# A change to a kernel

A Trainium2 kernel in raw Bass. Each change is traced through the code before it is run; then its result is given, and at the end why.

## The inputs

From the reference program:

~~~python
D_MODEL = 1024
BATCH = 1
SEQ = 256
DEPTH = 2
MEM_LEN = 256
MLA_HEADS = 8
MLA_NOPE_DIM = 64
MLA_ROPE_DIM = 32
MLA_V_DIM = 64
Q_LORA_RANK = 384
KV_LORA_RANK = 256
ROPE_THETA = 10000.0
DIL_HEADS = 8
DIL_HEAD_DIM = 64
DIL_PATTERNS = ((128, 1), (512, 4), (2048, 16))
N_BUCKETS = 32
MAX_DISTANCE = 2048
X_HEADS = 4
X_HEAD_DIM = D_MODEL // X_HEADS
D_FF = 4 * D_MODEL
Q_BLOCK = 128
EPS = 1e-6
MLA_WIDTH = MLA_HEADS * MLA_V_DIM
DIL_WIDTH = DIL_HEADS * DIL_HEAD_DIM
MIX_WIDTH = MLA_WIDTH + DIL_WIDTH
MLA_QK_DIM = MLA_NOPE_DIM + MLA_ROPE_DIM
IN_WIDTH = Q_LORA_RANK + KV_LORA_RANK + MLA_ROPE_DIM + 3 * DIL_WIDTH
DEPTH_2 = 1
D_MIX = D_MODEL
HEAD_DIM = 64
SG_WIDTH = D_MIX // 2
SG_GROUPS = SG_WIDTH // HEAD_DIM
SG_CHUNK = 128
NSA_WIDTH = D_MIX - SG_WIDTH
NSA_HEADS = NSA_WIDTH // HEAD_DIM
NSA_KV_HEADS = 2
NSA_GROUP = NSA_HEADS // NSA_KV_HEADS
KV_WIDTH = NSA_KV_HEADS * HEAD_DIM
N_BRANCH = 3
CMP_BLOCK = 32
CMP_STRIDE = 16
CMP_HIDDEN = 256
SLC_BLOCK = 64
def setup_inputs(seed=0):
    out = dict(first_inputs(seed))
    for name, value in second_inputs(seed + 1).items():
        if name != "x":
            out[name + "_2"] = value
    return out
def setup_inputs(seed=0):
    import zlib
    import numpy as np
    out = dict(_drawn_inputs(seed))
    spreads = {}
    factors = {'norm_mix_g_2': 2.695,
     'sg_ln_g_2': 8.0,
     'sg_ln_b_2': 8.0,
     'sg_b_2': 2.82,
     'q_norm_g_2': 8.0,
     'k_norm_g_2': 8.0,
     'cmp_b1_2': 8.0,
     'cmp_b2_2': 8.0,
     'mix_out_g_2': 3.217,
     'norm_mem_g_2': 8.0,
     'mem_kv_norm_g_2': 8.0,
     'mem_q_norm_g_2': 8.0,
     'mem_k_norm_g_2': 8.0,
     'norm_ffn_g_2': 7.173}
    for name, (base, spread) in spreads.items():
        noise = np.random.default_rng([zlib.crc32(name.encode()), seed]).standard_normal(out[name].shape)
        drawn = base * np.exp(spread * noise) if base else spread * noise
        out[name] = __import__('jax').numpy.asarray(drawn.astype(out[name].dtype))
    for name, factor in factors.items():
        out[name] = (out[name] * factor).astype(out[name].dtype)
    return out
~~~

## The kernel

This version passes the check below. Parts that the changes do not touch are left out, as marked.

~~~python
from contextlib import ExitStack
import numpy as np
import concourse.bass as bass
from concourse import mybir
F32 = mybir.dt.float32
F32R = mybir.dt.float32r
I32 = mybir.dt.int32
ALU = mybir.AluOpType
ACT = mybir.ActivationFunctionType
AX = mybir.AxisListType
P = 128
T = 256
# ... lines 13 to 16 left out
DEPTH = 2
# ... lines 18 to 79 left out
GELU_A, GELU_B = 0.044715, (2 / np.pi) ** 0.5
PER = {
    "slab_used": 64, "stat_mm": 7, "kpe_mm": 1, "scores": 16, "p_turned": 16, "pv": 16, "o_turned": 8,
    "first_bank": 5,
# ... lines 84 to 90 stand in the diff
CREDIT = ["slab_lo", "root", "a_evac", "up_scaled", "x_new"]
TE_ORDER = (
    [("pair", 0), ("stat", 0), ("slab", 2), ("slab", 3), ("slab", 4), ("slab", 5), ("stat", 1),
     ("slab", 6), ("kpe", 0), ("slab", 7)] + [("scores", u) for u in range(4)] + [("slab", 8), ("slab", 9),
# ... lines 95 to 100 left out
    + [("slab", s) for s in range(20, 24)] + [("stat", 2), ("pair", 24), ("stat", 3), ("slab", 26),
# ... lines 102 to 104 left out
     ("stat", 4), ("pair", 32), ("stat", 5)]
    + [("slab", s) for s in range(34, 64)] + [("stat", 6)])
WARM = {("pair", 0): ("z0", 4), ("turn", 0): ("turn0", 1), ("pv", 0): ("o0", 1), ("pv", 7): ("xv0", 2), ("pair", 24): ("xq0", 3),
        ("pair", 32): ("up0", 3), }
WARM_2 = {("pair", 0): ("y0", 4), ("hs", 1): ("hs1", 2), ("cht", 0): ("cht0", 3), ("slab", 9): ("gates", 10), ("slab", 10): ("kc", 4),
# ... lines 110 to 112 left out
TE_ORDER_2 = (
    [("pair", 0), ("stat", 0), ("slab", 2), ("slab", 3), ("slab", 4), ("hs", 0), ("sgw", 0), ("sgw", 1),
# ... lines 115 to 124 left out
    + [("slab", s) for s in range(19, 23)] + [("pair", 23), ("stat", 1), ("hs", 6), ("hs", 7)]
    + [("scores", u) for u in range(12, 16)] + [("turn", 12), ("turn", 13), ("pv", 12), ("turn", 14), ("pv", 13),
     ("turn", 15), ("pv", 14), ("pv", 15)] + [("ot", 4), ("ot", 5)]
    + [("slab", 25), ("slab", 26), ("pair", 27), ("stat", 2)] + [("slab", s) for s in range(29, 51)]
# ... lines 129 to 157 left out
def bank_uses_2():
    uses = []
    for kind, n in TE_ORDER_2:
        if kind == "slab":
            uses += slab_banks_2(n)
        elif kind == "pair":
# ... lines 164 to 174 left out
        elif kind == "mem":
            uses.append((f"mem{n}", "act_lo", 10 + 2 * n))
        else:
            signal = {"stat": "root", "sgw": "sgw_evac", "hs": "hs_root", "vturn": "vblk", "cht": "ch_evac",
# ... lines 179 to 185 left out
ONCE = [
# ... lines 187 to 191 left out
    "ch_lo", "kc_evac", "neg_rstd", "g_poly", "g_out", "ln_center", "ln_done", "vblk", "c_biased", "c_ready",
# ... lines 193 to 195 left out
def slab_banks(s):
    if s < 3:
        return [(f"z{s}", "z_evac", s + 1)]
    if s < 7:
        return [(f"z{s}", "z_evac", s + 2)]
    if s < 9:
        return [(f"z{s}", "v_evac", 2 * (s - 6))]
    if s < 11:
        return [(f"uq{b}", "z_evac", 9 + b) for b in (2 * (s - 9), 2 * (s - 9) + 1)]
    if s == 11:
        return [("uk0", "z_evac", 14), ("uk1", "z_evac", 16), ("uv0", "v_evac", 5), ("uv1", "v_evac", 6)]
    for first, name, signal, done in ((12, "xk", "xkv_evac", 1), (16, "xv", "xkv_evac", 5), (20, "mix", "a_evac", 1),
                                      (24, "xq", "z_evac", 17), (28, "xo", "a_evac", 5)):
        if s < first + 4:
            return [(f"{name}{s - first}", signal, done + s - first)]
# ... lines 211 to 214 left out
def bank_uses():
    uses = []
    for kind, n in TE_ORDER:
# ... lines 218 to 221 left out
        elif kind == "pair":
            uses += slab_banks(n) + slab_banks(n + 1)
        elif kind == "stat":
            uses.append((f"stat{n}", "root", n + 1))
# ... lines 226 to 252 left out
def build(nc, A, out):
    ctx = ExitStack()
    with ctx:
        def sem(name):
            return ctx.enter_context(nc.semaphore(name))
        def sb(name, shape, dt=F32, on=ctx):
            return on.enter_context(nc.sbuf_tensor(name, shape, dt))
        raw = sb("raw", [P, RAW, SLAB])
# ... lines 261 to 266 stand in the diff
        cst = sb("cst", [P, C_END])
        toep = sb("toep", [P, HEADS, T])
        rope = sb("rope", [P, T])
        rope_q = sb("rope_q", [P, T])
        rope_k = sb("rope_k", [P, T])
        g_all = sb("g_all", [P, DEPTH, G_PITCH])
        g_pre = sb("g_pre", [P, DEPTH + 1, 8])
        g_next = sb("g_next", [P, 8])
        g_cur = sb("g_cur", [P, G_PITCH])
# ... lines 276 to 285 stand in the diff
        qk_dil = sb("qk_dil", [P, KD, T])
        probs = sb("probs", [P, P_RING, 512])
        p_t = sb("p_t", [P, PT_RING, 512])
        early = ExitStack()
        with early:
# ... lines 291 to 305 left out
        sig = {name: sem(name) for name in PER}
        raw_loaded = [sem(f"raw_loaded{r}") for r in range(RAW)]
        i_load = {n: sem("i_" + n) for n in ("cst", "x", "mem", "gains", "pos", "relb", "rows", "skew", "toep", "gains_2",
# ... lines 309 to 321 left out
        once = {name: sem("b2_" + name) for name in ONCE}
        def value(name, layer, n):
            return layer * PER[name] + (n + (PER[name] if name in CREDIT else 0))
# ... lines 325 to 329 left out
        def twice(ap):
            return ap.unsqueeze(1).broadcast_to([ap.shape[0], 2, T])
# ... lines 332 to 426 left out
        def split_lo(dve, layer, s):
# ... lines 428 to 433 left out
            ins.then_inc(sig["slab_lo"], 1)
        USES = bank_uses()
        NU = len(USES)
# ... lines 437 to 441 left out
        def bank(use, layer=0):
            return banks[(INDEX_2 if second(layer) else INDEX)[use] % N_BANKS]
        def open_bank(pe, layer, use):
            n = (INDEX_2 if second(layer) else INDEX)[use] - N_BANKS
            if second(layer) and n >= 0:
                _, name, count = USES_2[n]
                if name in once:
                    pe.wait_ge(once[name], count)
                else:
                    pe.wait_ge(sig[name], value(name, DEPTH, count))
# ... lines 452 to 454 left out
            _, name, count = USES[n % NU]
            pe.wait_ge(sig[name], value(name, layer, count - (PER[name] if n < 0 else 0)))
# ... lines 457 to 464 left out
        def columns_slab(pe, layer, s, o, src_hi, src_lo, ready=None, first=True, last=True):
            pe.wait_ge(sig["slab_lo"], value("slab_lo", layer, s + 1))
# ... lines 467 to 475 left out
        def slab_pair(pe, layer, s, names, ready):
            outs = [open_bank(pe, layer, name) for name in names]
            for n in range(2):
                pe.wait_ge(sig["slab_lo"], value("slab_lo", layer, s + n + 1))
            for k in range(8):
                pe.wait_ge(sig["act_hi"], value("act_hi", layer, ready + k + 1))
                tiles = []
                for n, o in enumerate(outs):
                    wh, wl = w_view(layer, s + n, 256)
                    if second(layer) and s + n == 1:
                        tiles.append((o[:, 0:T], wh[:, k, 0:P], wl[:, k, 0:P], act_hi[:, k], act_lo[:, k], True))
                        for i in range(TI):
                            t = slice(P * i, P * i + P)
                            tiles.append((o[:, T + P * i:T + P * i + P], act_hi[:, k, t], act_lo[:, k, t],
                                          wh[:, k, P:2 * P], wl[:, k, P:2 * P], False))
                    else:
                        for m in range(2):
                            tiles.append((o[:, T * m:T * m + T], wh[:, k, P * m:P * m + P], wl[:, k, P * m:P * m + P],
                                          act_hi[:, k], act_lo[:, k], m == 0))
# ... lines 495 to 500 left out
                pe.wait_ge(sig["act_lo"], value("act_lo", layer, ready + k + 1))
# ... lines 502 to 507 left out
        def half_slab(pe, layer, s, o, src_hi, src_lo, half):
            pe.wait_ge(sig["slab_lo"], value("slab_lo", layer, s + 1))
# ... lines 510 to 519 left out
        def rows_slab(pe, layer, s, o, src_hi, src_lo):
            pe.wait_ge(sig["slab_lo"], value("slab_lo", layer, s + 1))
# ... lines 522 to 535 left out
                return 0, range(4 * u, 4 * u + 4), 1
            return 1, range(2 * u - 4, 2 * u - 2), 2
        def x_unit(u):
            return u % 2, (2 * (u // 2), 2 * (u // 2) + 1)
# ... lines 540 to 545 stand in the diff
            return tile[:, :, :].rearrange("p a b -> p (a b)")
        def v2(name, n):
            return value(name, DEPTH, n)
        k_pairs = k_t[:, 2:6, :]
        out_gain = flat(k_t)[:, 512:1536].rearrange("p (b n) -> p b n", b=2)
# ... lines 551 to 553 left out
        ch_hi, ch_lo = flat(o_hi)[:, 960:1080], flat(o_lo)[:, 960:1080]
        ch_rows = sumsq[0:30, :].rearrange("p (a n) -> p a n", a=2)
        ch_x, ch_y, ch_z = rope[:, 0:120], rope_q[:, 0:120], rope_k[:, 0:120]
# ... lines 557 to 578 left out
        def _(sp):
# ... lines 580 to 586 left out
            def load(layer, s):
                sp.wait_ge(sig["slab_lo"], value("slab_lo", layer, s - RAW + 1))
# ... lines 589 to 595 left out
            for s in range(59):
                sp.wait_ge(sig["slab_lo"], v2("slab_lo", s - RAW + 1))
# ... lines 598 to 613 left out
        def _(pool):
            def add_squares(layer, norm):
                for j in range(1, 3):
                    pool.wait_ge(sig["square"], value("square", layer, 4 * norm + j + 1))
                    pool.tensor_tensor(sumsq[:, :], sumsq[:, :], sq_next[:, :], ALU.add)\
                        .then_inc(sig["sumsq"], 1)
            def add_new_squares(layer, norm):
                for j in range(2):
                    pool.wait_ge(sig["square"], value("square", layer, 4 * norm + 2 * j + 2))
# ... lines 623 to 635 left out
            for name, row in (("pre_mix_g", G_PRE_MIX), ("post_mix_g", G_POST_MIX), ("mem_g", G_MEM),
# ... lines 637 to 640 left out
                pool.dma_start(v_mla[row:row + n, 0, 0:2 * P].rearrange("r (l c) -> r l c", l=DEPTH),
                               A[name].rearrange("l (r c) -> r l c", c=P)).then_inc(i_load["gains"], 16)
# ... lines 643 to 652 left out
            for layer in range(DEPTH):
                for norm in range(1, 7):
                    if norm % 2:
                        add_squares(layer, norm)
                    else:
                        add_new_squares(layer, norm)
# ... lines 659 to 673 left out
            for n in range(4):
                if n < TI:
                    pool.wait_ge(once["b_part"], n + 1)
                    pool.wait_ge(sig["o_evac"], v2("o_evac", n + 1))
                else:
                    pool.wait_ge(sig["o_evac"], v2("o_evac", n + 1))
# ... lines 680 to 684 left out
        def _(act):
# ... lines 686 to 700 left out
            act.activation(root[:, 0:TI], row_sum[:, 0:TI], ACT.Sqrt, scale=1.0 / D, bias=eps)\
                .then_inc(i_stat, 1)
            def scaled_hi(layer, first, src, dst, gain, n=8, src_ready=None, square=None, gains=g_cur, k0=0, k1=None):
                for k in range(k0, n if k1 is None else k1):
# ... lines 705 to 707 left out
                    act.activation(dst[:, k], src[:, k], ACT.Copy, scale=gains[:, gain + k:gain + k + 1])\
                        .then_inc(sig[name], 1)
                    if square is not None and k % 2:
                        if gains is g_cur or gains is g_next:
# ... lines 712 to 715 left out
                    if square in (2, 4, 6) and (gains is g_cur or gains is g_next) and k == 2:
                        act.activation(eps_tile, branch_root, ACT.Square, scale=(8 * EPS) ** 0.5)\
                            .then_inc(sig["eps_sq"], 1)
            def squares(layer, norm, j, src):
                if j >= 2:
                    act.wait_ge(sig["sumsq"], value("sumsq", layer, 2 * norm + j - 1))
                act.activation(halves(sumsq[:, :] if j == 0 else sq_next[:, :]), src, ACT.Square)\
                    .then_inc(sig["square"], 1)
            def root_of(layer, stat, use, width, d=D):
                act.wait_ge(sig["stat_mm"], value("stat_mm", layer, stat + 1))
                act.activation(root[:, 0:width], bank(use, layer)[:, 0:width], ACT.Sqrt, scale=1.0 / d, bias=eps)\
                    .then_inc(sig["root"], 1)
            def branch_root_of(layer, stat):
                act.wait_ge(sig["stat_mm"], value("stat_mm", layer, stat + 1))
                act.activation(branch_root, bank(f"stat{stat}", layer)[:, 0:T], ACT.Sqrt, scale=1.0 / D, bias=eps)\
                    .then_inc(sig["root"], 1)
            def x_root_of(layer, stat, use, width):
                act.wait_ge(sig["stat_mm"], value("stat_mm", layer, stat + 1))
                act.activation(root[:, 0:width], bank(use, layer)[:, 0:width], ACT.Sqrt, scale=1.0 / D)\
                    .then_inc(sig["root"], 1)
            def load_table(func):
                act.activation(small[:, 12:13], eps, func)
            def branch_out(layer, norm, first_slab, first, per_bank=1):
                name = {2: "mix", 4: "xo", 6: "down"}[norm]
                pos = {2: 1, 4: 3, 6: 5}[norm]
# ... lines 741 to 749 left out
            def exps(layer, u, heads, keys, col, src=None, step=1):
                act.wait_ge(sig["neg_max"], value("neg_max", layer, u + 1))
# ... lines 752 to 754 left out
                for h in range(heads):
                    r = w[:, h, :] if src is None else src[:, h, :]
                    c = slice(col + step * h, col + step * h + 1)
                    ins = act.activation(w[:, h, :], r, ACT.Exp, bias=neg_max[:, c], accum_out=row_sum[:, c])
# ... lines 759 to 781 left out
            scaled_hi(0, 0, x_t, act_hi, 0, square=0, gains=g_pre[:, 0, :])
# ... lines 783 to 790 left out
            act.activation(rope[:, :], rope_k[:, :], ACT.Sin).then_inc(i_sin, 1)
            act.wait_ge(i_evac, 8)
            act.wait_ge(i_mem_evac, 4)
            for layer in range(DEPTH):
                act.wait_ge(sig["gains"], value("gains", layer, 1))
                split_hi(act, layer, 3)
                (x_root_of if layer else root_of)(layer, 0, "stat0", T + TI)
                split_hi(act, layer, 4)
                split_hi(act, layer, 5)
                split_hi(act, layer, 6)
# ... lines 801 to 806 stand in the diff
                split_hi(act, layer, 7)
                split_hi(act, layer, 8)
                act.wait_ge(sig["c_norm"], value("c_norm", layer, 2))
                scaled_hi(layer, 0, latents, o_hi, G_Q, n=5)
# ... lines 811 to 814 left out
                for u in range(4):
                    causal_exps(layer, u)
                    if u in (1, 2):
                        b = u - 1
                        act.wait_ge(sig["slab_used"], value("slab_used", layer, 8 + b))
                        for t in range(TI):
                            act.activation(v_dil[:, t, T * b:T * b + T], bank(f"z{7 + b}")[:, T * t:T * t + T],
                                           ACT.Copy, scale=rstd[:, T + t:T + t + 1]).then_inc(sig["v_evac"], 1)
# ... lines 823 to 867 left out
                scaled_hi(layer, 16, x_t, act_hi, G_PRE_X, square=2,
                          src_ready=lambda k: act.wait_ge(sig["x_new"], value("x_new", layer, k + 1)))
# ... lines 870 to 888 left out
                scaled_hi(layer, 24, x_t, act_hi, G_PRE_MLP, square=4,
                          src_ready=lambda k: act.wait_ge(sig["x_new"], value("x_new", layer, 8 + k + 1)))
# ... lines 891 to 897 left out
                act.wait_ge(sig["g_next"], value("g_next", layer, 1))
                scaled_hi(layer, 32, x_t, act_hi, 0, square=6, gains=g_next,
                          src_ready=lambda k: act.wait_ge(sig["x_new"], value("x_new", layer, 16 + k + 1)))
                split_hi(act, layer, 66)
            def head_square(n, src, dst, ready, count):
                act.wait_ge(once[ready], count)
# ... lines 904 to 916 left out
            def gelu_in(b):
                dst = (v_dil if b < 2 else vx)[:, :, 256 * (b % 2):256 * (b % 2) + 256]
                act.wait_ge(sig["slab_used"], v2("slab_used", 12 + b))
                for i in range(TI):
                    ins = act.activation(dst[:, i], bank(f"g{b}", DEPTH)[:, T * i:T * i + T], ACT.Copy,
                                         scale=rstd[:, T + i:T + i + 1])
# ... lines 923 to 979 left out
            act.wait_ge(sig["slab_used"], v2("slab_used", 10))
# ... lines 981 to 1015 left out
            act.wait_ge(sig["slab_used"], v2("slab_used", 15))
# ... lines 1017 to 1035 left out
            for n in range(2):
                act.wait_ge(sig["slab_used"], v2("slab_used", 18 + n))
# ... lines 1038 to 1059 left out
            scaled_hi(DEPTH, 16, x_t, act_hi, N_MEM, square=1, gains=g_2,
# ... lines 1061 to 1075 left out
            scaled_hi(DEPTH, 24, x_t, act_hi, N_FFN, square=2, gains=g_2,
# ... lines 1077 to 1093 left out
        def _(dve):
# ... lines 1095 to 1102 left out
            ang, turns, r = rope, rope_q, rope_k
# ... lines 1104 to 1120 left out
            for b in range(4):
                dve.wait_ge(i_turned, b + 1)
                dve.tensor_copy(x_t[:, 2 * b:2 * b + 2, :], halves(banks[b][:, :])).then_inc(i_evac, 1)
# ... lines 1124 to 1127 left out
            dve.reciprocal(row_inv[:, 0:TI], root[:, 0:TI]).then_inc(i_inv, 1)
# ... lines 1129 to 1132 left out
            def inverse_root(layer, stat, dst, src):
                n = stat + 1 if second(layer) else {0: 1, 1: 2, 3: 3, 5: 4}[stat]
                dve.wait_ge(sig["root"], value("root", layer, stat + 1))
                dve.reciprocal(dst, src).then_inc(sig["rstd"], 1)
                dve.wait_ge(sig["rstd"], value("rstd", layer, n))
            def rest(layer, name, n, src, gain, hi, lo, gains=g_cur):
                hi_name = "act_hi" if name == "act_lo" else "c_hi"
                k = (n - 1) % 8
                dve.wait_ge(sig[hi_name], value(hi_name, layer, n))
                dve.scalar_tensor_tensor(lo[:, k], src[:, k], gains[:, gain + k:gain + k + 1],
                                         hi[:, k].bitcast(F32), ALU.mult, ALU.subtract).then_inc(sig[name], 1)
            def scaled(layer, use, dst, scale, slab=None, cols=None):
# ... lines 1145 to 1147 left out
                dve.scalar_tensor_tensor(dst, halves(b), scale, twice(rstd[:, 0:T]), ALU.mult, ALU.mult)\
                    .then_inc(sig["z_evac"], 1)
            def bias_and_max(layer, u):
# ... lines 1151 to 1164 left out
                dve.tensor_reduce(neg_max[:, c:c + step * (n - 1) + 1:step], dst, AX.X, ALU.max, negate=True)\
                    .then_inc(sig["neg_max"], 1)
# ... lines 1167 to 1171 left out
            def o_out(layer, b, u, col, n):
                dve.wait_ge(sig["probs"], value("probs", layer, u + 1))
                dve.reciprocal(row_inv[:, col:col + n], row_sum[:, col:col + n]).then_inc(sig["rinv"], 1)
# ... lines 1175 to 1183 left out
            def o_rest(layer, b, tile0, i):
                dve.wait_ge(sig["o_hi"], value("o_hi", layer, b + 1))
                t = slice(P * i, P * i + P)
                dve.tensor_tensor(o_lo[:, tile0:tile0 + 4, t], bank(f"ot{b}", layer)[:, :].rearrange(
# ... lines 1188 to 1197 stand in the diff
                    if k < 7:
                        times_root(k + 1)
                    dve.wait_ge(sig["x_part"], value("x_part", layer, 8 * norm + k + 1))
                    dve.scalar_tensor_tensor(x_t[:, k], qk_dil[:, k], g_cur[:, gain + k:gain + k + 1],
                                             x_t[:, k], ALU.mult, ALU.add).then_inc(sig["x_new"], 1)
                    if k:
# ... lines 1204 to 1210 stand in the diff
                for j in range(4):
                    pair = x_t[:, 2 * j:2 * j + 2, :]
                    dve.tensor_tensor(pair, pair, twice(back_scale), ALU.mult).then_inc(sig["x_back"], 1)
                dve.wait_ge(sig["x_back"], value("x_back", layer, 4 * norm + 4))
            def hidden_up(layer, used, split):
                for b in range(17):
                    if b < 16:
# ... lines 1218 to 1220 left out
                        dve.scalar_tensor_tensor(halves(probs[:, b % P_RING, :]), halves(bank(f"up{b}", layer)[:, :]),
                                                 0.0, twice(rstd[:, 0:T]), ALU.max, ALU.mult)\
# ... lines 1223 to 1229 left out
            for k in range(8):
                rest(0, "act_lo", k + 1, x_t, 0, act_hi, act_lo, g_pre[:, 0, :])
# ... lines 1232 to 1242 left out
            dve.wait_ge(i_sin, 1)
            chained(dve.memset(rope[0:64, :], 1.0))
            chained(dve.tensor_scalar(rope_q[:, :], rope[:, :], MLA_SCALE, None, ALU.mult))
            dve.wait_ge(i_evac, 8)
# ... lines 1247 to 1254 stand in the diff
                scaled(layer, "z0", latents[:, 0:2, :], 1.0, 0)
                scaled(layer, "z1", latents[:, 2:4, :], 1.0, 1)
                split_lo(dve, layer, 4)
                dve.wait_ge(i_load["rows"], 16)
# ... lines 1259 to 1261 left out
                dve.tensor_tensor(latents[:, 4, :], bank("z3")[:, 0:T], rstd[:, 0:T], ALU.mult)\
                    .then_inc(sig["z_evac"], 1)
                dve.wait_ge(sig["rope_k"], value("rope_k", layer, 1))
                dve.tensor_tensor(latents[:, 5, :], bank("z3")[:, T:2 * T], rope_k[:, :], ALU.mult)\
                    .then_inc(sig["z_evac"], 1)
                split_lo(dve, layer, 6)
# ... lines 1268 to 1274 stand in the diff
                inverse_root(layer, 1, rstd_c[:, :, :], halves(root[:, 0:2 * T]))
                for n, (a, b) in enumerate(((0, 3), (3, 5))):
                    dve.tensor_tensor(latents[:, a:b, :], latents[:, a:b, :],
                                      rstd_c[:, n, :].unsqueeze(1).broadcast_to([P, b - a, T]), ALU.mult)\
                        .then_inc(sig["c_norm"], 1)
                dve.wait_ge(sig["c_norm"], value("c_norm", layer, 2))
# ... lines 1281 to 1284 left out
                def query_bank(b):
# ... lines 1286 to 1289 left out
                    dve.tensor_tensor(q_t[:, 2 * b:2 * b + 2, :], halves(bank(f"uq{b}")[:, :]), twice(rope_q[:, :]),
                                      ALU.mult).then_inc(sig["z_evac"], 1)
# ... lines 1292 to 1302 left out
                for k in range(4):
                    rest(layer, "act_lo", 8 + k + 1, mem_t, G_MEM, act_hi, act_lo)
# ... lines 1305 to 1307 left out
                for k in range(4, 8):
                    rest(layer, "act_lo", 8 + k + 1, mem_t, G_MEM, act_hi, act_lo)
                for b in range(2):
                    dve.wait_ge(sig["first_bank"], value("first_bank", layer, 3 + b))
                    for half in range(2):
                        src = halves(bank(f"uk{b}")[64 * half:64 * half + 64, :])
                        dst = k_t[0:64, 4 * b:4 * b + 4, :].rearrange("p (m a) t -> p m a t", a=2)[:, :, half, :]
                        dve.tensor_copy(dst, src).then_inc(sig["z_evac"], 1)
# ... lines 1316 to 1347 left out
                inverse_root(layer, 3, rstd[:, 0:T], root[:, 0:T])
                def x_query(b):
                    scaled(layer, f"xq{b}", q_t[:, 2 * b:2 * b + 2, :], X_SCALE, 24 + b)
                def x_max(u):
                    dve.wait_ge(sig["scores"], value("scores", layer, u + 1))
                    c = 32 + 2 * (u - 12)
                    dve.tensor_reduce(neg_max[:, c:c + 2], halves(bank(f"scores{u}")[:, :]), AX.X, ALU.max,
                                      negate=True).then_inc(sig["neg_max"], 1)
# ... lines 1356 to 1376 left out
                back_inverse(layer, 0)
                rescaled(layer, 0)
# ... lines 1379 to 1382 left out
                inverse_root(layer, 5, rstd[:, 0:T], root[:, 0:T])
                hidden_up(layer, 33, 35)
                back_inverse(layer, 1)
                rescaled(layer, 1)
                for s in range(51, 66):
                    split_lo(dve, layer, s)
                dve.tensor_copy(g_next[:, :], g_pre[:, layer + 1, :]).then_inc(sig["g_next"], 1)
                dve.wait_ge(sig["g_next"], value("g_next", layer, 1))
                residual(layer, 6, 2, 8, G_POST_MLP, 32, 0, g_next)
# ... lines 1392 to 1397 left out
            def head_norms(n, targets, width):
                r = head_sq[:, n % 2, 0:width]
                dve.wait_ge(once["hs_root"], n + 1)
                dve.reciprocal(r, r).then_inc(once["hs_rstd"], 1)
# ... lines 1402 to 1408 left out
            def key_value(n):
                dve.wait_ge(sig["slab_used"], v2("slab_used", n + 2))
                b = bank(f"y{n + 1}", DEPTH)
                dve.tensor_tensor(k_t[:, n, :], b[:, 0:T], rstd[:, 0:T], ALU.mult)
                dve.tensor_tensor(v_mla[:, :, P * n:P * n + P], b[:, T:2 * T].rearrange("p (i c) -> p i c", i=TI),
                                  rstd[:, T:T + TI].unsqueeze(2).broadcast_to([P, TI, P]), ALU.mult)\
                    .then_inc(once["y_evac"], 1)
            def queries(n):
                dve.wait_ge(sig["slab_used"], v2("slab_used", n + 4))
                dve.tensor_tensor(q_t[:, 2 * n:2 * n + 2, :], halves(bank(f"y{n + 3}", DEPTH)[:, :]),
                                  twice(rstd[:, 0:T]), ALU.mult).then_inc(once["y_evac"], 1)
            def hidden_rows(kind):
                dve.wait_ge(sig["slab_used"], v2("slab_used", 7 + 2 * kind))
                dve.tensor_copy(ch_rows[:, kind], bank(f"ch{kind}", DEPTH)[0:30, 0:256]).then_inc(once["ch_rows"], 1)
            def hidden(kind):
# ... lines 1424 to 1437 left out
                dve.scalar_tensor_tensor(ch_lo[:, c], z, 0.5, ch_hi[:, c].bitcast(F32), ALU.mult, ALU.subtract)\
                    .then_inc(once["ch_lo"], 1)
# ... lines 1440 to 1455 left out
            def attention_out(b):
# ... lines 1457 to 1459 left out
                dve.wait_ge(sig["probs"], v2("probs", u + 1))
                dve.reciprocal(row_inv[:, c], row_sum[:, c]).then_inc(sig["rinv"], 1)
                dve.wait_ge(sig["rinv"], v2("rinv", b + 1))
                then_next(dve.tensor_tensor(coef[:, n, i], gates[:, i, :, n], row_inv[:, c], ALU.mult))
                dve.wait_ge(sig["pv"], v2("pv", u + 1))
                if b >= 2:
# ... lines 1466 to 1475 stand in the diff
            def rests(b, first, gain):
                for k in (2 * b, 2 * b + 1):
                    rest(DEPTH, "act_lo", first + k + 1, x_t, gain, act_hi, act_lo, gains=g_2)
            split_lo(dve, DEPTH, 3)
            inverse_root(DEPTH, 0, rstd[:, :], root[:, 0:T + TI])
            dve.tensor_scalar(neg_rstd, rstd[:, T:T + TI], -1.0, None, ALU.mult).then_inc(once["neg_rstd"], 1)
            dve.wait_ge(sig["slab_used"], v2("slab_used", 1))
            for v in range(2):
                for odd in range(2):
                    r = slice(64 * v, 64 * v + 64)
                    ins = dve.tensor_tensor(k_t[64 * odd:64 * odd + 64, 2 + v:5 + v:2, 0:T - odd],
                                            halves(bank("y0", DEPTH)[r, :])[:, :, odd:T],
                                            rstd[r, odd:T].unsqueeze(1).broadcast_to([64, 2, T - odd]), ALU.mult)
# ... lines 1489 to 1503 left out
            dve.reciprocal(mem_stat[:, 2:4], mem_stat[:, 0:2]).then_inc(once["mem_inv"], 1)
# ... lines 1505 to 1526 left out
            dve.wait_ge(sig["slab_used"], v2("slab_used", 11))
# ... lines 1528 to 1541 left out
            then_next(dve.reciprocal(flat_gates, flat_gates))
# ... lines 1543 to 1547 left out
            turned_out(DEPTH, 2)
            split_lo(dve, DEPTH, 15)
            gelu_poly(1)
            attention_out(0)
            turned_out(DEPTH, 4)
# ... lines 1553 to 1560 stand in the diff
            dve.tensor_tensor(v_dil[:, :, :], v_dil[:, :, :], ln_stat[:, 0:2].unsqueeze(2).broadcast_to([P, TI, 512]),
                              ALU.add).then_inc(once["ln_center"], 1)
            attention_out(1)
            gelu_poly(2)
# ... lines 1565 to 1567 left out
            then_next(dve.reciprocal(ln_stat[:, 4:6], ln_stat[:, 2:4]))
# ... lines 1569 to 1595 left out
            for k in range(8):
                dve.wait_ge(sig["act_hi"], v2("act_hi", 10 + k - k % 2))
                dve.scalar_tensor_tensor(act_lo[:, k], bank(f"mem{k // 2}", DEPTH)[:, T * (k % 2):T * (k % 2) + T],
                                         g_2[:, N_KV + k:N_KV + k + 1], act_hi[:, k].bitcast(F32),
                                         ALU.mult, ALU.subtract).then_inc(sig["act_lo"], 1)
# ... lines 1601 to 1608 left out
            then_next(dve.reciprocal(c_sum, c_sum))
# ... lines 1610 to 1615 left out
            def memory_keys(n):
                dve.wait_ge(sig["slab_used"], v2("slab_used", 16 + n))
# ... lines 1618 to 1641 left out
            def memory_key_norms(n):
                pair = kx_t[:, 2 * n:2 * n + 2, :]
                head_norms(4 + n, [(pair, pair, N_MK, 0, 512)], 512)
# ... lines 1645 to 1648 left out
            def over_norms(n):
                c = slice(2 * n, 2 * n + 2)
                dve.wait_ge(once["ab_root"], n + 1)
                then_next(dve.reciprocal(ab_stat[:, c], ab_stat[:, c]))
# ... lines 1653 to 1671 left out
            inverse_root(DEPTH, 1, rstd[:, 0:T], root[:, 0:T])
            for n in range(2):
                dve.wait_ge(sig["slab_used"], v2("slab_used", 24 + n))
                dve.tensor_tensor(q_t[:, 2 * n:2 * n + 2, :], halves(bank(f"mq{n}", DEPTH)[:, :]),
                                  twice(rstd[:, 0:T]), ALU.mult).then_inc(once["mq_evac"], 1)
            for n in range(2):
                pair = q_t[:, 2 * n:2 * n + 2, :]
                head_norms(6 + n, [(pair, pair, N_MQ, 0, 512)], 512)
            for u in range(12, 16):
                dve.wait_ge(sig["scores"], v2("scores", u + 1))
                c = 32 + 2 * (u - 12)
                dve.tensor_reduce(neg_max[:, c:c + 2], halves(bank(f"scores{u}", DEPTH)[:, :]), AX.X, ALU.max,
                                  negate=True).then_inc(sig["neg_max"], 1)
# ... lines 1685 to 1704 left out
            inverse_root(DEPTH, 2, rstd[:, 0:T], root[:, 0:T])
# ... lines 1706 to 1711 left out
        def _(pe):
# ... lines 1713 to 1730 left out
            pe.wait_ge(i_load["gains"], 16 * 9)
# ... lines 1732 to 1763 left out
            def sum_tokens(layer, b, norm, both):
                pe.wait_ge(sig["sumsq"], value("sumsq", layer, 2 * norm + 2))
                parts = [(src, a) for src in (sumsq, sq_next) for a in range(2)]
                for n, (src, a) in enumerate(parts):
                    if n == 2:
                        pe.wait_ge(sig["square"], value("square", layer, 4 * norm + 4))
# ... lines 1770 to 1776 left out
            def sum_new_tokens(layer, b, norm, both):
                pe.wait_ge(sig["eps_sq"], value("eps_sq", layer, norm // 2))
                parts = [eps_tile] + [qk_dil[:, k, :] for k in (0, 1, 4, 5)]
                for n, src in enumerate(parts):
                    if n in (1, 3):
                        pe.wait_ge(sig["sumsq"], value("sumsq", layer, 2 * norm + (n + 1) // 2))
# ... lines 1783 to 1789 left out
            def scores(layer, u):
                b = open_bank(pe, layer, f"scores{u}")
                if u < 12:
                    i, heads, kt = unit(u % 6)
                    if u == 0:
                        pe.wait_ge(sig["z_evac"], value("z_evac", layer, 8))
                    if u == 6:
                        pe.wait_ge(sig["z_evac"], value("z_evac", layer, 16))
# ... lines 1798 to 1807 left out
                else:
                    i, heads = x_unit(u - 12)
                    pe.wait_ge(sig["z_evac"], value("z_evac", layer, 18 + heads[0]))
# ... lines 1811 to 1821 left out
            def pv(layer, u):
                n, opens, _ = o_bank(u)
                b = open_bank(pe, layer, f"o{n}") if opens else bank(f"o{n}")
                name, count = pt_signal(u)
                pe.wait_ge(sig[name], value(name, layer, count))
# ... lines 1827 to 1849 left out
            def slab(layer, s):
                names = [u for u, _, _ in slab_banks(s)]
                if s in (9, 10):
                    wh, wl = w_view(layer, s, 512)
                    pe.wait_ge(sig["slab_lo"], value("slab_lo", layer, s + 1))
# ... lines 1855 to 1866 left out
                elif s == 11:
                    pe.wait_ge(sig["slab_lo"], value("slab_lo", layer, s + 1))
# ... lines 1869 to 1888 left out
                elif s in (7, 8) or 16 <= s < 20:
                    rows_slab(pe, layer, s, open_bank(pe, layer, names[0]), act_hi, act_lo)
                elif s < 48:
                    b = open_bank(pe, layer, names[0])
                    wait = None
                    if s == 12:
                        def wait(k):
                            pe.wait_ge(sig["act_lo"], value("act_lo", layer, 8 + k + 1))
# ... lines 1897 to 1899 left out
                    columns_slab(pe, layer, s, b, *((o_hi, o_lo) if from_o else (act_hi, act_lo)), ready=wait)
# ... lines 1901 to 1906 left out
            def down_slab(layer, s, b, c):
                pe.wait_ge(sig["slab_lo"], value("slab_lo", layer, s + 1))
# ... lines 1909 to 1923 left out
            def kpe(layer, _):
                b = open_bank(pe, layer, "kpe")
                pe.wait_ge(sig["z_evac"], value("z_evac", layer, 5))
                pe.matmul(b[:, 0:T], sel, latents[:, 5, :], start=True, stop=True).then_inc(sig["kpe_mm"], 1)
            def pair(layer, s):
# ... lines 1929 to 1936 left out
            steps = {"half": half, "rest": rest_of, "slab": slab, "pair": pair, "stat": stat, "kpe": kpe, "scores": scores, "turn": turn, "pv": pv, "ot": turn_o}
# ... lines 1938 to 2030 left out
            def pv_2(u):
                n, opens, _ = o_bank_2(u)
                b = open_bank(pe, DEPTH, f"o{n}") if opens else bank(f"o{n}", DEPTH)
                name, count = pt_signal(u)
                pe.wait_ge(sig[name], v2(name, count))
# ... lines 2036 to 2051 left out
            def turn_o_2(n):
# ... lines 2053 to 2056 left out
                else:
                    pe.wait_ge(sig["o_evac"], v2("o_evac", n + 1))
# ... lines 2059 to 2070 left out
            def slab_2(s):
                names = [u for u, _, _ in slab_banks_2(s)]
                act_parts, o_parts = (act_hi, act_lo), (o_hi, o_lo)
                if s == 2:
                    b = open_bank(pe, DEPTH, names[0])
                    pe.wait_ge(sig["slab_lo"], v2("slab_lo", s + 1))
# ... lines 2077 to 2086 left out
                elif 5 <= s < 9:
                    kind, half = divmod(s - 5, 2)
                    b = open_bank(pe, DEPTH, names[0]) if half == 0 else bank(f"ch{kind}", DEPTH)
                    pe.wait_ge(sig["slab_lo"], v2("slab_lo", s + 1))
# ... lines 2091 to 2097 left out
                elif s == 10:
                    b = open_bank(pe, DEPTH, names[0])
                    pe.wait_ge(sig["slab_lo"], v2("slab_lo", s + 1))
                    pe.wait_ge(once["ch_lo"], 2)
# ... lines 2102 to 2109 left out
                elif s == 9:
                    b = open_bank(pe, DEPTH, names[0])
                    pe.wait_ge(sig["slab_lo"], v2("slab_lo", s + 1))
# ... lines 2113 to 2122 left out
                elif s in (25, 26):
                    wh, wl = w_view(DEPTH, s, 512)
                    pe.wait_ge(sig["slab_lo"], v2("slab_lo", s + 1))
                    pe.wait_ge(sig["o_lo"], v2("o_lo", 6))
# ... lines 2127 to 2135 left out
                elif s < 43:
                    wait = None
                    if s == 15:
                        def wait(k):
                            pe.wait_ge(sig["act_lo"], v2("act_lo", 8 + k + 1))
                    b = open_bank(pe, DEPTH, names[0])
                    if s == 19:
                        pe.wait_ge(sig["o_lo"], v2("o_lo", 4))
                    columns_slab(pe, DEPTH, s, b, *(o_parts if 19 <= s < 23 else act_parts), ready=wait)
                else:
                    n, c = divmod(s - 43, 4)
                    b = open_bank(pe, DEPTH, names[0]) if c == 0 else bank(f"down{n}", DEPTH)
                    if n == 0:
                        pe.wait_ge(sig["h_lo"], v2("h_lo", 4 * c + 4))
# ... lines 2150 to 2175 left out
~~~

## The check

Each version is built for the chip and then run in the instruction-level simulator with its race detector on. The run must end, and the outputs must be finite and agree with the reference within bounds. A version can fail by a data race, a semaphore race, a deadlock, NaN or inf, wrong values, a read of memory that it has not written, or a refusal by the build. The simulator fills memory that was never written with NaN and refuses most reads of bytes that still belong to an earlier tile. The race detector takes semaphore waits and drains, with what follows from them, as order. Queue order serves between TensorE's matmuls and transposes, except in the row-tile case below; on another engine it does not order a compute instruction's write after an earlier compute instruction's read, whatever the distance. It also counts as data races, when nothing orders them, two engines on one PSUM bank and 32-partition quadrant, reads included; two matmuls from different row tiles of one tiling mode into one bank and quadrant; and two Pool instructions in which different Q7 cores both read or both write the same 16 partitions, the cores being counted from each operand's start partition. A wait on an engine's compute instruction covers its earlier compute instructions. Most reads of SBUF or PSUM bytes last written under another tensor's name are refused, padding included.

## Change 1, to the kernel above

~~~diff
--- before.py
+++ after.py
@@ -84,7 +84,7 @@
     "sumsq": 12,
     "slab_hi": 64, "act_hi": 32, "eps_sq": 3, "square": 24, "root": 7, "c_square": 1, "c_hi": 5, "kpe": 1,
     "v_evac": 6, "probs": 16, "pt_a": 8, "xkv_evac": 8, "o_hi": 8, "a_evac": 12, "h_sq": 16,
-    "slab_lo": 64, "act_lo": 32, "rstd": 4, "back_inv": 3, "x_back": 12, "gains": 1, "g_next": 1, "rope_k": 1, "z_evac": 20, "c_norm": 2,
+    "slab_lo": 64, "act_lo": 32, "rstd": 4, "back_inv": 3, "x_back": 8, "both_roots": 1, "gains": 1, "g_next": 1, "rope_k": 1, "z_evac": 20, "c_norm": 2,
     "c_lo": 5, "biased": 12, "neg_max": 16, "pt_v": 8, "o_evac": 8, "rinv": 8, "o_lo": 8,
     "x_part": 24, "x_new": 24, "up_scaled": 16, "h_lo": 16,
 }
@@ -261,6 +261,7 @@
         w_hi = sb("w_hi", [P, RING, SLAB], F32R)
         w_lo = sb("w_lo", [P, RING, SLAB], F32R)
         x_t = sb("x_t", [P, KD, T])
+        neg_max = sb("neg_max", [P, 48])
         act_hi = sb("act_hi", [P, KD, T], F32R)
         act_lo = sb("act_lo", [P, KD, T], F32R)
         mem_t = sb("mem_t", [P, KD, T])
@@ -276,10 +277,9 @@
         g_2 = sb("g_2", [P, N_ROWS])
         sumsq = sb("sumsq", [P, 2 * T])
         sq_next = sb("sq_next", [P, 2 * T])
-        root = sb("root", [P, 2 * T + 32])
+        root = sb("root", [P, 2 * T + 64])
         rstd = sb("rstd", [P, T + TI])
         rstd_c = sb("rstd_c", [P, 2, T])
-        neg_max = sb("neg_max", [P, 48])
         row_sum = sb("row_sum", [P, 48])
         row_inv = sb("row_inv", [P, 48])
         small = sb("small", [P, 16])
@@ -540,6 +540,7 @@
         def x_unit_2(u):
             return u // 2, (2 * (u % 2), 2 * (u % 2) + 1)
         branch_root = root[:, T + TI:2 * T + TI]
+        down_inverse = rope_k[:, :]
         back_scale, eps_tile = rstd_c[:, 0, :], rstd_c[:, 1, :]
         latents = vx[:, :, :].rearrange("p i n -> p (i n)").rearrange("p (k t) -> p k t", t=T)
         def flat(tile):
@@ -801,6 +802,8 @@
                 act.wait_ge(sig["z_evac"], value("z_evac", layer, 4))
                 act.activation(kx_t[:, 0:5, :], latents[:, 0:5, :], ACT.Square).then_inc(sig["c_square"], 1)
                 act.wait_ge(sig["stat_mm"], value("stat_mm", layer, 2))
+                if layer:
+                    act.wait_ge(sig["back_inv"], value("back_inv", layer - 1, 3))
                 act.activation(root[:, 0:T], bank("stat1")[:, 0:T], ACT.Sqrt, scale=1.0 / Q_RANK, bias=eps)
                 act.activation(root[:, T:2 * T], bank("stat1")[:, T:2 * T], ACT.Sqrt, scale=1.0 / KV_RANK,
                                bias=eps).then_inc(sig["root"], 1)
@@ -1188,10 +1191,16 @@
                     "p (a t) -> p a t", a=4), o_hi[:, tile0:tile0 + 4, t].bitcast(F32), ALU.subtract)\
                     .then_inc(sig["o_lo"], 1)
             def residual(layer, stat, norm, a_first, gain, next_first, next_gain, next_gains=g_cur):
+                factor = branch_root if norm or layer == 0 else down_inverse
                 def times_root(k):
-                    dve.tensor_tensor(x_t[:, k], x_t[:, k], branch_root, ALU.mult).then_inc(sig["x_part"], 1)
-                dve.wait_ge(sig["x_back"], value("x_back", layer, 4 * norm))
+                    dve.tensor_tensor(x_t[:, k], x_t[:, k], factor, ALU.mult).then_inc(sig["x_part"], 1)
+                if norm:
+                    dve.wait_ge(sig["x_back"], value("x_back", layer, 4 * norm))
                 dve.wait_ge(sig["root"], value("root", layer, stat + 1))
+                if norm == 0 and layer:
+                    dve.wait_ge(sig["x_new"], value("x_new", layer - 1, 24))
+                    dve.tensor_tensor(down_inverse, down_inverse, branch_root, ALU.mult).then_inc(sig["both_roots"], 1)
+                    dve.wait_ge(sig["both_roots"], value("both_roots", layer - 1, 1))
                 dve.wait_ge(sig["a_evac"], value("a_evac", layer, a_first + 4))
                 times_root(0)
                 for k in range(8):
@@ -1204,7 +1213,7 @@
                         rest(layer, "act_lo", next_first + k, x_t, next_gain, act_hi, act_lo, next_gains)
                 rest(layer, "act_lo", next_first + 8, x_t, next_gain, act_hi, act_lo, next_gains)
             def back_inverse(layer, norm):
-                dve.reciprocal(back_scale, branch_root).then_inc(sig["back_inv"], 1)
+                dve.reciprocal(down_inverse if norm == 2 else back_scale, branch_root).then_inc(sig["back_inv"], 1)
                 dve.wait_ge(sig["back_inv"], value("back_inv", layer, norm + 1))
             def rescaled(layer, norm):
                 dve.wait_ge(sig["square"], value("square", layer, 8 * norm + 12))
@@ -1247,8 +1256,6 @@
             for layer in range(DEPTH):
                 dve.tensor_copy(g_cur[:, :], g_all[:, layer, :]).then_inc(sig["gains"], 1)
                 dve.wait_ge(sig["gains"], value("gains", layer, 1))
-                if layer:
-                    back_inverse(layer - 1, 2)
                 split_lo(dve, layer, 3)
                 inverse_root(layer, 0, rstd[:, :], root[:, 0:T + TI])
                 dve.tensor_tensor(rope_k[:, :], rope[:, :], rstd[:, 0:T], ALU.mult).then_inc(sig["rope_k"], 1)
@@ -1268,7 +1275,8 @@
                 scaled(layer, "z4", qk_dil[:, 2:4, :], DIL_SCALE, 4)
                 split_lo(dve, layer, 7)
                 if layer:
-                    rescaled(layer - 1, 2)
+                    dve.wait_ge(sig["z_evac"], value("z_evac", layer, 5))
+                    back_inverse(layer - 1, 2)
                 scaled(layer, "z5", qk_dil[:, 4:6, :], 1.0, 5)
                 split_lo(dve, layer, 8)
                 scaled(layer, "z6", qk_dil[:, 6:8, :], 1.0, 6)
@@ -1466,10 +1474,11 @@
                     dve.wait_ge(once["b_sum"], i + 1)
                 branch(i, bank(f"o{b}", DEPTH)[:, :], coef[:, n, i], b < 2).then_inc(sig["o_evac"], 1)
             def update(b, after, n, done, count):
-                dve.wait_ge(sig[done], v2(done, count))
                 pair = x_t[:, 2 * b:2 * b + 2, :]
                 if n == 0:
-                    dve.wait_ge(sig["x_back"], v2("x_back", 0))
+                    dve.tensor_tensor(pair, pair, twice(down_inverse), ALU.mult).then_inc(sig["x_back"], 1)
+                    dve.wait_ge(sig["x_back"], v2("x_back", b + 1))
+                dve.wait_ge(sig[done], v2(done, count))
                 dve.tensor_tensor(pair, halves(bank(after + str(b), DEPTH)[:, :]), pair, ALU.add)\
                     .then_inc(once["w_evac"], 1)
                 dve.wait_ge(once["w_evac"], n + b + 1)
@@ -1553,8 +1562,8 @@
             gelu_out(0)
             gelu_out(1)
             split_lo(dve, DEPTH, 16)
+            dve.wait_ge(once["ch_lo"], 2)
             back_inverse(DEPTH - 1, 2)
-            rescaled(DEPTH - 1, 2)
             dve.wait_ge(once["g_out"], 2)
             then_next(dve.tensor_reduce(ln_stat[:, 0:2], v_dil[:, :, :], AX.X, ALU.add))
             then_next(dve.tensor_scalar(ln_stat[:, 0:2], ln_stat[:, 0:2], -1.0 / 512, None, ALU.mult))
~~~

### Trace

1. The hunks, in order.
- PER: `x_back` goes from 12 to 8, and `both_roots` (1) is added, so `sig` gains one semaphore.
- SBUF: `neg_max` (192 bytes per partition) moves up behind `x_t`. `root` grows from 544 to 576 columns (128 bytes).
- `down_inverse = rope_k[:, :]` is a new view.
- ACT: for layer 1, a wait on `back_inv` precedes the stat1 writes of `root[:, 0:2T]`.
- `residual`: layer 1, norm 0 uses `down_inverse`, multiplied by `branch_root`, with `both_roots`.
- `back_inverse` for norm 2 writes `rope_k`.
- DVE layer start: `back_inverse(layer - 1, 2)` is removed.
- DVE after `split_lo(dve, layer, 7)`: `rescaled` is replaced by a `z_evac` 5 wait and `back_inverse(layer - 1, 2)`.
- `update`: each pair is scaled by `down_inverse` at n == 0, counted on `x_back`.
- DVE second block: `rescaled(DEPTH - 1, 2)` is removed and a `ch_lo` 2 wait is added before `back_inverse`.

2. Counts of `x_back`. Only `rescaled(layer, 0)` and `rescaled(layer, 1)` remain, with 4 increments each, so 8 per layer. In layer 0, norm 1 waits for 4 and norm 2 for 8. In layer 1 these are 12 and 16. In the second block `v2("x_back", b + 1)` is 17 to 20, met by the four multiplies in `update`. For norm 0 the removed wait asked for the count already reached by a previous rescale, which no longer exists. The counts agree.

3. Count of `both_roots`. The value is `value("both_roots", 0, 1)` = 1, and the only increment is in layer 1, norm 0. DVE waits right after its own increment. This closes.

4. Storage. Growth is 128 bytes per partition. `branch_root` is columns 258 to 513 of `root`, inside both the old and the new width. `down_inverse` is [128, 256] fp32, and its `twice` view has the same form as the one for `back_scale`. All new operands are SBUF fp32 on DVE, hence legal by type.

5. Is `rope_k` free when `back_inverse(0, 2)` writes it? In layer 1 DVE writes `rope_k` from `rope` and `rstd`, then reads it for `latents[:, 5, :]`. That read carries the fifth `z_evac`: z0, z1, z2 are 1 to 3, `latents[:, 4]` is 4, `latents[:, 5]` is 5, and `slab_banks` gives z3 the count 5. The added wait `value("z_evac", layer, 5)` orders the write behind that read. Query banks read `rope_q`, not `rope_k`. Any other reader would be in lines left out.

6. Does `branch_root` survive until it is inverted? The down branch root of layer 0 lies in columns 258 to 513. Layer 1's `x_root_of(..., "stat0", T + TI)` writes only columns 0 to 257. The next overlap is ACT's `root[:, T:2 * T]` at stat1, columns 256 to 511. The added `act.wait_ge(sig["back_inv"], value("back_inv", layer - 1, 3))` asks for 3: `back_inv` has 3 per layer, and layer 0 gives 1 and 2 by norms 0 and 1. The third increment must come from `back_inverse(0, 2)` in layer 1 on DVE. The data is therefore protected, but only if DVE can reach that instruction.

7. What does DVE need before that instruction? Its layer 1 order in the printed lines reads: `split_lo` 3, `inverse_root` 0, `rope_k`, z0, z1, `split_lo` 4, latents 4 and 5, `split_lo` 6, z4, `split_lo(dve, layer, 7)`, the `z_evac` 5 wait, then `back_inverse(layer - 1, 2)`. The low part of slab 7 is the remainder after the high part, so `split_lo` 7 consumes the result of `split_hi` 7. The wait in its body is in the lines left out. The count for slab 7 of layer 1 in `slab_hi` (64 per layer) would be 64 + 8 = 72.

8. Where does ACT produce that high part? Its layer 1 order reads: `split_hi` 3, `x_root_of`, `split_hi` 4, 5, 6, then `z_evac` 4, the `kx_t` Square, `stat_mm` 2, the new `back_inv` wait, two Sqrt activations, and only then `split_hi(act, layer, 7)` and `split_hi(act, layer, 8)`. ACT's stream is in order: the Trainium skill gives ScalarE and VectorE strict FIFO queues. With ACT stopped at the new wait, `slab_hi` stays at 64 + 7 = 71.

9. Could another source free either side? The numbering is the same on both engines: at the end of a layer ACT splits slab 66, which is slab 2 of the next layer, and then takes 3 to 8 in turn. DVE runs to 65 before its last residual, takes 66 after it, and goes on at 3. So slab 7's high part is not made earlier. `back_inv` is incremented only inside `back_inverse`, and the earlier call at the layer start has been deleted. Before the change that call ran ahead of `split_lo` 3, so nothing in ACT's stat1 step depended on slab 7.

10. The cycle: ACT at stat1 of layer 1 waits for `back_inv` 3, with 2 reached. DVE waits in `split_lo` 7 for `slab_hi` 72, with 71 reached. Neither wait depends on timing. Could layer 0 avoid it? `if layer:` skips the wait there, so layer 0 runs through. Layer 1 cannot. TensorE does not help either: it can finish stat 1 and then needs `slab_lo` 7 and 8 for later slabs.

11. Remaining places, briefly. Removing `rescaled(0, 2)` also removes its wait on `square`. In `residual` the `rest` calls wait for `act_hi` of each chunk of the scaled copy, so ACT's scaled reads of `x_t` are covered before layer 1 rewrites it. In the second block `ch_z` lives in `rope_k[:, 0:120]`, and the added `ch_lo` 2 wait, on an instruction that reads `z`, stands before `back_inverse` overwrites it. In `update` the multiply is followed by its own `x_back` wait before the add. No earlier fault appears in layer 0.

12. Weighing. The buffer lifetimes and counts are consistent, but the wait guarding `branch_root` sits before ACT's `split_hi` 7, while the instruction that satisfies it sits after DVE's `split_lo` 7. This is met on every schedule in layer 1. One unprinted link is the wait within `split_lo`. If it were absent, the split would read unordered data, which the passing code cannot be doing. The forecast is a deadlock between ACT and DVE.

Verdict before the run: it deadlocks (chance of passing: 4 in 100).

### Result

The version deadlocked.

~~~text
DeadlockException: Deadlock detected!
simulate(): machine quiescent with 56 timeline(s) still parked — deadlock:
  core 0 I-1161: parked on SemWait { wait: SyncWait { sync_type: semaphore, id: 127, ant_name: Some("back_inv"), wait_mode: sem_ge_imm, wait_value: Some(3), wait_reg: None }, receive_overhead_ns: 8 }
  core 0 I-207: parked on SemWait { wait: SyncWait { sync_type: semaphore, id: 124, ant_name: Some("slab_lo"), wait_mode: sem_ge_imm, wait_value: Some(136), wait_reg: None }, receive_overhead_ns: 0 }
  core 0 I-2888: parked on SemWait { wait: SyncWait { sync_type: semaphore, id: 109, ant_name: Some("slab_hi"), wait_mode: sem_ge_imm, wait_value: Some(72), wait_reg: None }, receive_overhead_ns: 7 }
  core 0 I-500: parked on SemWait { wait: SyncWait { sync_type: semaphore, id: 112, ant_name: Some("square"), wait_mode: sem_ge_imm, wait_value: Some(30), wait_reg: None }, receive_overhead_ns: 35 }
[cut]
~~~

## Trying a fix

Step 10's cycle: I-1161 is ACT's new `back_inv` 3 wait, and I-2888 is DVE's `slab_hi` 72 wait for slab 7. A repair must invert the root before `split_lo(dve, layer, 7)`, still behind `z_evac` 5, keeping ACT's guard on `branch_root`.

~~~diff
--- before.py
+++ after.py
@@ -1274,8 +1274,8 @@
                 split_lo(dve, layer, 6)
                 scaled(layer, "z4", qk_dil[:, 2:4, :], DIL_SCALE, 4)
-                split_lo(dve, layer, 7)
                 if layer:
                     dve.wait_ge(sig["z_evac"], value("z_evac", layer, 5))
                     back_inverse(layer - 1, 2)
+                split_lo(dve, layer, 7)
                 scaled(layer, "z5", qk_dil[:, 4:6, :], 1.0, 5)
                 split_lo(dve, layer, 8)
~~~

The failed run already got DVE past z4 with ACT parked, so the moved reciprocal can run there and release ACT's stat1 writes. ACT then makes slab 7's high part. No count or byte changes, and the read of `rope_k` for `latents[:, 5, :]` stays ahead of its overwrite. The remaining risk is a later fault that the deadlock hid, in the lifetime of `rope_k` or in the second block, where some lines are left out. Chance of passing: 86 in 100.

The patched version passed the check.

The pass confirms that the moved `back_inverse` breaks the cycle, and the run now gets past the stall through the second block's `update` multiplies; the patched version was not run on a chip. It does not test each hunk alone. ACT's guard and the whole change stay. DVE's split of slab 7 now follows the `z_evac` 5 wait and the reciprocal. By the printed order the block could also stand before z4 (not run). The "must" before the patch was too strong: `split_hi(act, layer, 7)` ahead of ACT's guard might break the cycle too, as far as the lines left out allow it (not run).

## Why change 1 failed

ACT and DVE each meet their waits in program order, and by the code neither awaited count can be reached. Before the change the inversion ran at the layer's start, ahead of `split_lo(dve, layer, 3)`, so it needed nothing that ACT makes at or after stat1. The Trainium skill's page on debugging hangs names unsatisfiable semaphore waits as a cause, so a chip would hang too (not run).

The trace in hindsight. The forecast was right, and steps 6 to 10 decided it. Step 7 left the wait inside `split_lo` to left-out lines, and step 12 filled it with an inference from the passing code; the message's `slab_hi` wait settles that doubt. Step 5's sentence that any other reader of `rope_k` would be in lines left out passes over ACT's printed Sin read at setup, which DVE's `i_sin` wait already covers. Step 11's reading that `z` is `ch_z` still rests on left-out lines. The first run stopped before the new `update` multiplies; the patched version ran them and passed.

To carry over. When a change adds a wait on one engine, or moves the instruction on another engine that satisfies a wait, list what that second engine must pass first, and check that none of it depends on anything behind that wait.
